# A change to a kernel

A Trainium2 kernel in Tile for eight cores. Each change is traced through the code before it is run; then its result is given, and at the end why.

## The inputs

From the reference program:

~~~python
D_MODEL = 1024
BATCH = 1
SEQ = 1024
DEPTH = 2
ROPE_THETA = 10000.0
QBLOCK = 128
NORM_EPS = 1e-6
NEG_INF = -1e30
MLA_HEADS = 8
MLA_Q_LORA = 384
MLA_KV_LORA = 256
MLA_NOPE = 64
MLA_ROPE = 32
MLA_V = 64
SWA_HEADS = 8
SWA_KV_HEADS = 2
SWA_HD = 64
SWA_WINDOW = 128
DIFF_HEADS = 4
DIFF_HD = 64
FOX_HEADS = 8
FOX_HD = 64
FORGET_BIAS_MEAN = 3.0
EVEN_WIDTH = MLA_HEADS * MLA_V + SWA_HEADS * SWA_HD
ODD_WIDTH = DIFF_HEADS * 2 * DIFF_HD + FOX_HEADS * FOX_HD
EVEN_SPLITS = [MLA_Q_LORA, MLA_KV_LORA, MLA_ROPE, SWA_HEADS * SWA_HD,
               SWA_KV_HEADS * SWA_HD, SWA_KV_HEADS * SWA_HD, EVEN_WIDTH]
ODD_SPLITS = [DIFF_HEADS * 2 * DIFF_HD, DIFF_HEADS * 2 * DIFF_HD, DIFF_HEADS * 2 * DIFF_HD,
              FOX_HEADS * FOX_HD, FOX_HEADS * FOX_HD, FOX_HEADS * FOX_HD, FOX_HEADS, ODD_WIDTH]
EVEN_IN = sum(EVEN_SPLITS)
ODD_IN = sum(ODD_SPLITS)
kernel_name = 'hybrid_mla_swa_diff_fox_block'
_drawn_inputs = setup_float32
def setup_float32(seed: int = 0) -> dict:
    key = jax.random.key(0)
    ks = jax.random.split(key, 20)
    n_even = (DEPTH + 1) // 2
    n_odd = DEPTH // 2
    def nrm(k, shape, std):
        return std * jax.random.normal(k, shape, jnp.float32)
    return {
        'x': nrm(ks[0], (BATCH, SEQ, D_MODEL), 1.0),
        'c': nrm(ks[1], (BATCH, D_MODEL), 1.0),
        'w_ada': nrm(ks[2], (DEPTH, D_MODEL, 3 * D_MODEL), 0.5 * D_MODEL ** -0.5),
        'b_ada': nrm(ks[3], (DEPTH, 3 * D_MODEL), 0.01),
        'g_pre': 1.0 + nrm(ks[4], (DEPTH, D_MODEL), 0.02),
        'g_post': 1.0 + nrm(ks[5], (DEPTH, D_MODEL), 0.02),
        'ev_w_in': nrm(ks[6], (n_even, D_MODEL, EVEN_IN), D_MODEL ** -0.5),
        'ev_q_norm': 1.0 + nrm(ks[7], (n_even, MLA_Q_LORA), 0.02),
        'ev_kv_norm': 1.0 + nrm(ks[8], (n_even, MLA_KV_LORA), 0.02),
        'ev_w_uq': nrm(ks[9], (n_even, MLA_Q_LORA, MLA_HEADS * (MLA_NOPE + MLA_ROPE)), MLA_Q_LORA ** -0.5),
        'ev_w_ukv': nrm(ks[10], (n_even, MLA_KV_LORA, MLA_HEADS * (MLA_NOPE + MLA_V)), MLA_KV_LORA ** -0.5),
        'ev_sinks': nrm(ks[11], (n_even, SWA_HEADS), 0.5),
        'ev_w_out': nrm(ks[12], (n_even, EVEN_WIDTH, D_MODEL), EVEN_WIDTH ** -0.5),
        'od_w_in': nrm(ks[13], (n_odd, D_MODEL, ODD_IN), D_MODEL ** -0.5),
        'od_forget_bias': FORGET_BIAS_MEAN + nrm(ks[14], (n_odd, FOX_HEADS), 0.5),
        'od_lambda': nrm(ks[15], (n_odd, 4, DIFF_HD), 0.1),
        'od_subln': 1.0 + nrm(ks[16], (n_odd, 2 * DIFF_HD), 0.02),
        'od_w_out': nrm(ks[17], (n_odd, ODD_WIDTH, D_MODEL), ODD_WIDTH ** -0.5),
    }
def setup_float32(seed=0):
    import zlib
    import numpy as np
    out = dict(_drawn_inputs(seed))
    spreads = {}
    factors = {'b_ada': 3.006,
     'g_pre': 5.278,
     'g_post': 6.526,
     'ev_q_norm': 8.0,
     'ev_kv_norm': 8.0,
     'ev_sinks': 8.0,
     'od_subln': 8.0}
    for name, (base, spread) in spreads.items():
        noise = np.random.default_rng([zlib.crc32(name.encode()), seed]).standard_normal(out[name].shape)
        drawn = base * np.exp(spread * noise) if base else spread * noise
        out[name] = __import__('jax').numpy.asarray(drawn.astype(out[name].dtype))
    for name, factor in factors.items():
        out[name] = (out[name] * factor).astype(out[name].dtype)
    return out
def setup_inputs():
    return {k: jnp.asarray(v).astype(jnp.bfloat16) for k, v in setup_float32(0).items()}
~~~

## The kernel

This version passes the check below. Parts that the changes do not touch are left out, as marked.

~~~python
import math
import numpy as np
import ml_dtypes
from concourse import mybir
import concourse.bass as bass
from concourse.replica_groups import get_cc_xor_peer_info
BF = mybir.dt.bfloat16
F16 = mybir.dt.float16
F32 = mybir.dt.float32
AX = mybir.AxisListType
ALU = mybir.AluOpType
ACTF = mybir.ActivationFunctionType
GROUPS = [list(range(8))]
SEQ = 1024
NEG = -1e30
# ... lines 16 to 24 left out
def _rope(dim):
    inv = 1.0 / (10000.0 ** (np.arange(0, dim, 2, dtype=np.float32) / dim))
    ang = np.arange(SEQ, dtype=np.float32)[:, None] * inv[None, :].astype(np.float32)
    c, s = np.cos(ang).astype(np.float32), np.sin(ang).astype(np.float32)
    return np.concatenate([c, c], 1), np.concatenate([-s, s], 1)
def _tables():
# ... lines 31 to 45 stand in the diff
        def __init__(self, kind):
            self.kind, self.users, self.held = kind, [], False
    class Task:
        pass
    def __init__(self, caps, idle=None):
        self.caps, self.idle, self.tasks, self.base = caps, idle, [], 0.0
    def slot(self, kind):
        return Plan.Slot(kind)
    def add(self, eng, dur, fn, deps=(), use=(), at=0.0, bias=0.0):
        t = Plan.Task()
        t.eng, t.dur, t.fn, t.at, t.bias = eng, dur, fn, at, bias
        t.base = self.base
        t.deps = [d for d in deps if d is not None]
        t.use, t.start, t.end, t.succ = list(use), None, None, []
        t.n = len(self.tasks)
        for h in t.use:
            h.users.append(t)
        for d in t.deps:
            d.succ.append(t)
        self.tasks.append(t)
        return t
    def run(self):
        for t in reversed(self.tasks):
            t.prio = t.dur + max([u.prio + (HOP if u.eng != t.eng else 0.02) for u in t.succ] + [t.bias])
# ... lines 70 to 72 left out
        while left:
# ... lines 74 to 87 left out
            if not best:
                raise RuntimeError("plan is stuck: " + str([(t.eng, t.n, [u.kind for u in t.use]) for t in left if all(d.end is not None for d in t.deps)]) + str({k: len(v) for k, v in pools.items()}))
# ... lines 90 to 93 left out
            for h in t.use:
# ... lines 95 to 98 left out
                if all(u.end is not None for u in h.users):
                    pools[h.kind].append(max(u.end for u in h.users) + HOP)
# ... lines 101 to 103 left out
        for t in order:
            if t.eng == "PE":
                gap = t.start - last if last is not None else 0.0
                if self.idle and gap > 0.7:
                    self.idle(int(gap * 0.6 / 0.24))
                last = t.end
            if t.fn:
                t.fn()
        print("PLAN", max(t.end for t in self.tasks), {e: round(sum(t.dur for t in self.tasks if t.eng == e), 1) for e in ("PE", "DVE", "ACT", "POOL")})
# ... lines 113 to 119 stand in the diff
    upper_d = nc.inline_tensor(upper_np)
    id8_d = nc.inline_tensor(np.eye(8, dtype=np.float32).astype(ml_dtypes.bfloat16))
    pid = nc.sync.partition_id()
    with tc.sbuf_pool(name="per", bufs=1) as per, tc.sbuf_pool(name="wk", bufs=2) as wk, \
            tc.psum_pool(name="ps", bufs=7) as psP, tc.psum_pool(name="psW", bufs=1) as psW, \
            nc.allow_low_precision(reason="fp16 operands"), \
            tc.manual_schedule():
        def P(shape, dt, name, tag=None):
            return per.tile(shape, dt, name=name, tag=tag or name)
        def W(shape, dt, tag, bufs=None):
            return wk.tile(shape, dt, tag=tag, name=tag, **({} if bufs is None else {"bufs": bufs}))
# ... lines 131 to 138 left out
        rF = P([128, 8, 324], F16, "rF")
# ... lines 140 to 143 left out
        xall = P([128, 8, 1024], BF, "xall")
        cw = P([8, 128], BF, "cw")
        S.dma_start(out=cw[:], in_=ins["c"].rearrange("b (k p) -> (b k) p", p=128))
        id8 = P([8, 8], BF, "id8")
        A.dma_start(out=id8[:], in_=id8_d[:])
        wada0 = P([128, 8, 384], BF, "wada0", "wada")
# ... lines 150 to 156 stand in the diff
        ident = P([128, 128], F16, "ident")
        S.dma_start(out=ident[:], in_=ident_d[:])
        S.dma_start(out=cb[:, 0:128], in_=cb_d[:, 0:128])
# ... lines 160 to 166 stand in the diff
        S.dma_start(out=w0[:, :, 0:384], in_=w0d[:, :, 0:384])
        wu = P([128, 4352], BF, "wu")
        wuq = wu[:, 0:2304].rearrange("p (k n) -> p k n", k=3)
        wukv = wu[:, 2304:4352].rearrange("p (k n) -> p k n", k=2)
        w0g = P([128, 8, 1024], BF, "w0g", "T3")
        wo0 = P([128, 8, 1024], BF, "wo0", "T4")
        wo0d = ins["ev_w_out"][0].rearrange("(k p) n -> p k n", p=128)
        w1d = ins["od_w_in"][0].rearrange("(k p) n -> p k n", p=128)
# ... lines 175 to 181 stand in the diff
        lamp = P([128, 256], BF, "lamp")
        subln = P([128, 128], BF, "subln")
        upper = P([128, 128], F16, "upper")
        warm = P([1, 1], F32, "warm")
        V.memset(warm[:], 0.0)
        A.activation(warm[:], warm[:], ACTF.Exp)
        mhalf = P([128, 8], F32, "mhalf")
        G.memset(mhalf[:], -0.5)
        sM = P([128, 8, 322], F16, "sM", "SA")
        sS = P([128, 8, 322], F16, "sS", "SB")
        wz = P([128, 512], BF, "wz")
# ... lines 193 to 195 left out
        G.memset(sM[:, :, 320:322], 1.0)
        G.memset(sS[:, :, 320:322], 1.0)
        def rsqrt(ss, n, tag, mul=None):
# ... lines 199 to 205 left out
            G.tensor_tensor(r[:], t[:], mhalf[:, 0:width], op=ALU.pow)
# ... lines 207 to 214 left out
        with cc_cm as cc:
# ... lines 216 to 224 left out
            def a2a(dst, src, parts=None):
                sem = sems.pop(0)
                inc = 0
                for p, a, b in parts or [(128, 0, dst.shape[2])]:
                    inc += cc.remote_dma_broadcast_einops(dst[0:p, :, a:b], src[0:p, :, a:b], remote_sem=sem,
                                                          rearrange="R p S f -> S p R f")
                cc.wait_inc(sem, inc, acquire=[dst[:]])
            def allgather(dst, src):
                sem = sems.pop(0)
                inc = cc.remote_dma_broadcast_einops(dst[:], src[:], remote_sem=sem, repeat="R p f -> S p R f")
                cc.wait_inc(sem, inc, acquire=[dst[:]])
# ... lines 236 to 254 left out
            def ada_send(l, dst, ps):
# ... lines 256 to 259 left out
                allgather(dst, m)
# ... lines 261 to 264 left out
            jk = W([128, 1024], BF, "junk", bufs=1)
            ssx = W([128, 2], F32, "ssx")
            A.activation(jk[:, 0:512], xo[:, 0:512], ACTF.Square, accum_out=ssx[:, 0:1])
            V.scalar_tensor_tensor(jk[:, 512:1024], xo[:, 512:1024], 1.0, xo[:, 512:1024], op0=ALU.mult, op1=ALU.mult, accum_out=ssx[:, 1:2])
            r0 = rsqrt([ssx[:, 0:1], ssx[:, 1:2]], 1024, "r0")
            bps = pF([128, 6], BF)
            T.transpose(bps[:], bv[:], id8[0:6, 0:6])
            V.tensor_copy(bcol[:], bps[:])
            mod_ready = ada_send(0, mod0, aps)
            wada1 = P([128, 8, 384], BF, "wada1", "wada")
            after(S.dma_start(out=w0[:, :, 384:672], in_=w0d[:, :, 384:672]), mod_ready)
            S.dma_start(out=latn[:, 0:384], in_=ins["ev_q_norm"][0:1, :].broadcast_to([128, 384]))
            S.dma_start(out=latn[:, 384:640], in_=ins["ev_kv_norm"][0:1, :].broadcast_to([128, 256]))
# ... lines 278 to 284 stand in the diff
            S.dma_start(out=fbias[:], in_=ins["od_forget_bias"][0:1, :].broadcast_to([128, 8]))
            S.dma_start(out=lamp[:], in_=ins["od_lambda"][0:1].rearrange("o a b -> o (a b)").broadcast_to([128, 256]))
            S.dma_start(out=subln[:], in_=ins["od_subln"][0:1, :].broadcast_to([128, 128]))
            S.dma_start(out=upper[:], in_=upper_d[:])
            sx = P([128, 1], F32, "sx")
            V.scalar_tensor_tensor(sx[:], ssx[:, 0:1], 1024 * EPS, ssx[:, 1:2], op0=ALU.add, op1=ALU.add)
            id32 = W([128, 128], F32, "gt", bufs=1)
            V.tensor_scalar(id32[:], ident[:], 32.0, None, op0=ALU.mult)
            gps = pO([128, 32], BF)
            T.transpose(gps[:], gv[:], identB[0:32, 0:32])
            V.tensor_copy(gcol[:], gps[:])
            warm_pe(8)
            dh = W([128, 128], F16, "dh", bufs=1)
            V.tensor_scalar(dh[:], id32[:], r0[:], None, op0=ALU.mult)
            dl = W([128, 128], F16, "dl", bufs=1)
            V.scalar_tensor_tensor(dl[:], id32[:], r0[:], dh[:], op0=ALU.mult, op1=ALU.subtract)
            xT = [pT([128, 4, 128]) for _ in range(2)]
# ... lines 302 to 308 stand in the diff
                V.scalar_tensor_tensor(a[:], modf[:, 8:16], 1.0, gcol[:, 8 * l:8 + 8 * l], op0=ALU.add, op1=ALU.mult)
                h = P([128, 8, 128], F16, f"h{l}", "HT")
                for n in range(4):
                    V.tensor_scalar(h[:, n, :], src[0][:, n, :], a[:, n:n + 1], modf[:, n:n + 1], op0=ALU.mult, op1=ALU.add)
                    k = 4 + n
                    A.activation(h[:, k, :], src[1][:, n, :], ACTF.Identity, scale=a[:, k:k + 1], bias=modf[:, k:k + 1])
# ... lines 315 to 318 left out
            def proj(ps, lhs, w, a, b, order=None):
                n = w.shape[1]
                order = order or list(range(n))
                for k in order:
                    T.matmul(ps, lhs[:, k, :], w[:, k, a:b], start=(k == order[0]), stop=(k == order[-1]))
            def rope(out, src, H, D, cos, sin, tag):
                h2 = D // 2
                t1 = W([128, H, D], F32, "r1" + tag, bufs=1)
                t2 = W([128, H, D], F32, "r2" + tag, bufs=1)
                V.tensor_tensor(t2[:, :, 0:h2], src[:, :, h2:D], sin[:, 0:h2].unsqueeze(1).broadcast_to([128, H, h2]), op=ALU.mult)
                V.tensor_tensor(t2[:, :, h2:D], src[:, :, 0:h2], sin[:, h2:D].unsqueeze(1).broadcast_to([128, H, h2]), op=ALU.mult)
                V.tensor_tensor(t1[:], src, cos.unsqueeze(1).broadcast_to([128, H, D]), op=ALU.mult)
                V.tensor_tensor(out, t1[:], t2[:], op=ALU.add)
            def rope16(out, src, H, cos, sin, tag):
                z = W([128, H, 64], F16, "rz" + tag, bufs=2)
                A.activation(z[:], src, ACTF.Identity)
                def rotate():
                    t1 = W([128, H, 64], F16, "r1" + tag, bufs=1)
                    t2 = W([128, H, 64], F16, "r2" + tag, bufs=1)
                    V.tensor_tensor(t2[:, :, 0:32], z[:, :, 32:64], sin[:, 0:32].unsqueeze(1).broadcast_to([128, H, 32]), op=ALU.mult)
                    V.tensor_tensor(t2[:, :, 32:64], z[:, :, 0:32], sin[:, 32:64].unsqueeze(1).broadcast_to([128, H, 32]), op=ALU.mult)
                    V.tensor_tensor(t1[:], z[:], cos.unsqueeze(1).broadcast_to([128, H, 64]), op=ALU.mult)
# ... lines 341 to 353 stand in the diff
            lat = W([128, 640], F16, "lat", bufs=1)
            V.scalar_tensor_tensor(lat[:, 0:384], zc[:], rq[:], latn[:, 0:384], op0=ALU.mult, op1=ALU.mult)
            rkv = rsqrt([ssl[:, 1:2]], 256, "rkv", 16.0)
            krr = W([128, 1, 32], F16, "krr")
            rope(krr[:], zk[:, 256:288].rearrange("p (h d) -> p h d", h=1), 1, 32, c32, s32, "k32")
# ... lines 359 to 361 left out
            for k in range(3):
                T.transpose(tq[:, k, :], lat[:, k * 128:(k + 1) * 128], ident[:])
            A.activation(latT[:, 0:3, :], tq[:], ACTF.Identity)
            krp = pO([128, 128])
            T.matmul(krp[64:96, :], krr[:, 0, :], ident[:], start=True, stop=True)
            krT = W([96, 128], F16, "krT", bufs=1)
            V.tensor_copy(krT[64:96, :], krp[64:96, :])
            G.tensor_copy(sM[64:96, :, 128:256], krT[64:96, :].unsqueeze(1).broadcast_to([32, 8, 128]))
            tkv = pT([128, 2, 128], F16)
            for k in (3, 4):
                T.transpose(tkv[:, k - 3, :], lat[:, k * 128:(k + 1) * 128], ident[:])
            A.activation(latT[:, 3:5, :], tkv[:], ACTF.Identity)
# ... lines 374 to 379 left out
            for k in range(3):
                T.matmul(uqn[:], latT[:, k, :], wq4[:, k, :, 0:64], start=(k == 0), stop=(k == 2))
            qt = P([128, 8, 96], F16, "qt")
            rope(qt[:, :, 64:96], uqr[:], 8, 32, cq32, sq32, "q32")
            A.activation(qt[:, :, 0:64], uqn[:], ACTF.Copy, scale=96 ** -0.5)
            kTp = [pS([64, 4, 128]) for _ in range(2)]
            def kT_mm(g):
                for h in range(4):
                    for k in range(2):
                        T.matmul(kTp[g][:, h, :], wkv4[:, k, 4 * g + h, 0:64], latT[:, 3 + k, :], start=(k == 0), stop=(k == 1))
            kT_mm(0)
            A.activation(sM[0:64, 0:4, 128:256], kTp[0][:], ACTF.Identity)
            uv = pO([128, 8, 64])
            for k in range(2):
                T.matmul(uv[:], latT[:, 3 + k, :], wkv4[:, k, :, 64:128], start=(k == 0), stop=(k == 1))
            kT_mm(1)
            A.activation(sM[:, :, 256:320], uv[:], ACTF.Identity)
            V.tensor_copy(sM[0:64, 4:8, 128:256], kTp[1][:])
            for g in range(2):
                qtp = pT([128, 4, 128], F16)
                for h in range(4):
                    T.transpose(qtp[0:96, h, :], qt[:, 4 * g + h, :], ident[:])
                dst = sM[0:96, 4 * g:4 * g + 4, 0:128]
                if g == 0:
# ... lines 404 to 414 stand in the diff
            def tiled(pieces):
                tiles = []
                for p in sorted(pieces, key=lambda p: -len(p[2])):
                    for t in tiles:
                        if sum(len(q[2]) for q in t) + len(p[2]) <= 4:
                            t.append(p)
                            break
                    else:
                        tiles.append([p])
                return tiles
            class Att:
                def __init__(self, r, arow, naug, qaug, voff, dv, window, emit):
                    self.r, self.arow, self.naug = r, arow, naug
                    self.qaug, self.voff, self.dv, self.window, self.emit = qaug, voff, dv, window, emit
                    self.se, self.p = {}, {}
                def keys(self, i):
# ... lines 431 to 438 stand in the diff
                        for b in range(0, len(js), 4):
                            pieces.append((i, b // 4, js[b:b + 4]))
                    done = []
                    def one(tile):
# ... lines 443 to 513 stand in the diff
                def pv(self, pl, blocks, done):
                    m, dv, i0 = len(blocks), self.dv, blocks[0]
                    h, bx = pl.slot("ps"), {}
                    ks = {(i, j) for i in blocks for j in self.keys(i)}
                    mine = [d for d in done if d[0] & ks]
                    def mm():
                        bx["op"] = op = pS([128, m, dv + 1])
                        for n, i in enumerate(blocks):
                            js = self.keys(i)
                            for j in js:
                                T.matmul(op[:, n, :], self.p[i, j], self.r[:, j, self.voff:self.voff + dv + 1],
                                         start=(j == js[0]), stop=(j == js[-1]))
                    def ev():
                        op = bx["op"]
                        den = op[:, :, dv]
                        if self.window:
                            d = W([128, 4], F32, "den", bufs=4)
                            V.tensor_tensor(d[:, 0:m], den, self.se[i0][:, 0:m], op=ALU.add)
                            den = d[:, 0:m]
                        rec = W([128, 4], F32, "rec", bufs=8)
                        V.reciprocal(rec[:, 0:m], den)
                        V.tensor_tensor(self.emit[:, i0:i0 + m, :], op[:, :, 0:dv],
                                        rec[:, 0:m].unsqueeze(2).broadcast_to([128, m, dv]), op=ALU.mult)
                    t = pl.add("PE", len(ks) * (0.034 if dv < 100 else 0.066), mm, [d[2] for d in mine], [h] + [d[1] for d in mine])
                    return pl.add("DVE", 0.2 + (0.2 if self.window else 0.0) + 0.00105 * m * dv, ev, [t, self.sdep if self.window else None], [h])
                def build(self, pl, groups, deps, step, base=0.0):
# ... lines 540 to 546 stand in the diff
                    return outs_
            def group_T(pl, blocks, emits, deps):
                h, bx = pl.slot("ps"), {}
                def mm():
                    bx["t"] = t = pS([128, len(blocks), 128], F16)
                    for n, src in enumerate(blocks):
                        T.transpose(t[:, n, :], src, ident[:])
                t = pl.add("PE", 0.066 * len(blocks), mm, deps, [h])
                return [pl.add(e, d, lambda f=f: f(bx["t"]), [t], [h]) for e, d, f in emits]
            def project(pl, lhs, w, a, b, deps, at=0.0, parts=4, order=None, shape=None, bias=0.0):
# ... lines 557 to 559 left out
                def mm(p):
                    if p == 0:
                        bx["z"] = pS(shape or [128, b - a])
                    for k in ks[p * per_:(p + 1) * per_]:
                        T.matmul(bx["z"][:], lhs[:, k, :], w[:, k, a:b], start=(k == ks[0]), stop=(k == ks[-1]))
                t = None
                for p in range(parts):
                    t = pl.add("PE", max(0.000514 * (b - a), 0.03) * per_, lambda p=p: mm(p), deps + [t], [h], at=at, bias=bias)
                return t, h, bx
            def gate(pl, sg, lhs, w, c, deps, at):
                t, h, bx = project(pl, lhs, w, c, c + 512, deps, at)
# ... lines 571 to 575 left out
                return pl.add("DVE", 0.62, lambda: V.scalar_tensor_tensor(sg[:, c:c + 512], bx["t"][:], 1.0, bx["z"][:], op0=ALU.add, op1=ALU.mult), [t], [h, hg])
            def gate_row(pl, l, deps):
# ... lines 578 to 587 left out
                for b in range(2):
                    h = pl.slot("ps")
                    def mm(b=b):
# ... lines 591 to 596 left out
            def out_half(pl, og, ogT, wo, c0, ogs, ys, first, at, t=None):
                evs = []
                for n in range(2):
                    k = c0 + 2 * n
                    e = ("ACT", 0.27) if n == 0 else ("DVE", 0.2)
                    f = (lambda t, k=k: A.activation(ogT[:, k:k + 2, :], t[:], ACTF.Identity)) if n == 0 else (lambda t, k=k: V.tensor_copy(ogT[:, k:k + 2, :], t[:]))
                    evs += group_T(pl, [og[:, (k + q) * 128:(k + q + 1) * 128] for q in range(2)], [(*e, f)], [ogs[n]])
                h, bx = ys
                for y in range(2):
                    for n in range(2):
                        def mm(y=y, n=n):
                            if y not in bx:
                                bx[y] = pS([128, 512])
                            for q in range(2):
                                k = c0 + 2 * n + q
                                T.matmul(bx[y][:], ogT[:, k, :], wo[:, k, y * 512:(y + 1) * 512],
                                         start=(first and n == 0 and q == 0), stop=(not first and n == 1 and q == 1))
                        t = pl.add("PE", 0.53, mm, [evs[n], t], [h[y]], at=at)
                return t
            qaM = P([128, 8, 1], F16, "qaM")
            qaS = P([128, 8, 1], F16, "qaS")
            osM = P([128, 8, 64], F16, "osM")
            osS = P([128, 8, 64], F16, "osS")
            sg0 = P([128, 1024], F16, "sg0", "SG")
# ... lines 621 to 626 stand in the diff
            def rope_task(t, h, bx, out, H, c_, s_, tag, src):
                ev = {}
                def a_():
                    ev["rot"] = rope16(out, src(), H, c_, s_, tag)
                t = pl.add("ACT", 0.5 if H == 8 else 0.16, a_, [t], [h])
                return pl.add("DVE", 1.1 if H == 8 else 0.5, lambda: ev["rot"](), [t])
            t, hq, bq = project(pl, h0, w0, 672, 1184, [], parts=1)
            tq_ = rope_task(t, hq, bq, zrq[:], 8, cQ, sQ, "s64", lambda: bq["z"][:].rearrange("p (h d) -> p h d", h=8))
            t, hk, bk = project(pl, h0, w0, 1184, 1440, [], parts=1)
            tk_ = rope_task(t, hk, bk, zrk[:], 2, cK, sK, "k64", lambda: bk["z"][:, 0:128].rearrange("p (h d) -> p h d", h=2))
            done = [pl.add("ACT", 0.48, lambda: box.__setitem__("s_ready", A.activation(
                sS[:, :, 256:320].rearrange("p (g a) d -> p g a d", g=2),
                bk["z"][:, 128:256].rearrange("p (g d) -> p g d", g=2).unsqueeze(2).broadcast_to([128, 2, 4, 64]), ACTF.Identity)), [t], [hk])]
            for g in range(2):
                def q_ev(e, eng, g=g):
                    def run(tp):
                        dst, src = half[:, 2 * g:2 * g + 2, e, 0:128], tp[64 * e:64 * e + 64]
                        box["s_ready"] = A.activation(dst, src, ACTF.Identity)
                    return run
                eng = "ACT"
                done += group_T(pl, [zrq[:, 4 * g + 2 * b:4 * g + 2 * b + 2, :].rearrange("p h d -> p (h d)") for b in range(2)],
                                [(eng, 0.27, q_ev(e, eng)) for e in range(2)], [tq_])
            done += group_T(pl, [zrk[:].rearrange("p h d -> p (h d)")], [
                ("ACT", 0.48, lambda tp, g=g: box.__setitem__("s_ready", A.activation(
                    sS[0:64, 4 * g:4 * g + 4, 128:256], tp[g * 64:(g + 1) * 64].broadcast_to([64, 4, 128]), ACTF.Identity))) for g in range(2)], [tk_])
            def sent_swa():
                a2a(rS, sS, [(64, 0, 256), (128, 256, 322)])
                after(S.dma_start(out=wada1[:], in_=ins["w_ada"][1].rearrange("(k p) n -> p k n", p=128)), cc.last_trigger)
                S.dma_start(out=wo0[:, 0:4, :], in_=wo0d[:, 0:4, :])
                S.dma_start(out=wo0[:, 4:8, :], in_=wo0d[:, 4:8, :])
            def clear(r_, a, b):
                G.memset(r_[64:128, a:b, 0:256], 0.0)
# ... lines 659 to 665 stand in the diff
            pl.base = 0.0
            m_in = pl.add("LINK", 2.6, None)
            for r_ in (rD, rF):
                for q in (0, 4):
                    pl.add("POOL", 1.1, lambda r_=r_, q=q: clear(r_, q, q + 4), [s_in])
            mla = Att(rM, 96, 1, qaM, 256, 64, False, osM)
# ... lines 672 to 674 left out
            def sent_m():
                a2a(oM, osM)
                after(S.dma_start(out=w1qk[:, :, 0:512], in_=w1d[:, :, 0:512]), cc.last_trigger)
            def sent_s():
                a2a(oS, osS)
                after(S.dma_start(out=w1qk[:, :, 512:1024], in_=w1d[:, :, 512:1024]), cc.last_trigger)
                box["w1v"] = w1v = P([128, 8, 1024], BF, "w1v", "T3")
                S.dma_start(out=w1v[:, :, 0:512], in_=w1d[:, :, 1024:1536])
                for c in range(0, 1024, 512):
                    S.dma_start(out=w1f[:, :, c:c + 512], in_=w1d[:, :, 1536 + c:2048 + c])
                S.dma_start(out=wff[:], in_=w1d[:, :, 3072:3080])
                S.dma_start(out=w1v[:, :, 512:1024], in_=w1d[:, :, 2560:3072])
            m_out = pl.add("POOL", 1.4, sent_m, om)
# ... lines 688 to 699 left out
            m1, mtmp = P([128, 3], F32, "modme1"), P([128, 3], F32, "adat1")
# ... lines 701 to 758 left out
            G.tensor_tensor(r1[:], s1_[:], mhalf[:, 0:1], op=ALU.pow)
# ... lines 760 to 763 left out
            kaug = P([128, 8, 3], F16, "kaug")
            G.memset(kaug[:], 1.0)
            ones16 = P([128, 128], F16, "ones16")
            G.memset(ones16[:], 1.0)
            econst = P([128, 8], F32, "econst")
            G.memset(econst[:], math.e)
            qaF = P([128, 8, 3], F16, "qaF")
            G.memset(qaF[:], 1.0)
            sublc = P([128, 128], F32, "sublc")
            G.tensor_scalar(sublc[:], subln[:], 0.5 * (1.0 - LAM_INIT) * 128 ** 0.5, None, op0=ALU.mult)
# ... lines 774 to 776 left out
            for b in range(2):
                sl = slice(b * 512, (b + 1) * 512)
                if b == 0:
                    V.tensor_scalar(xh[:, sl], x1[:, sl], r1[:], 32.0, op0=ALU.mult, op1=ALU.mult)
                else:
                    A.activation(xh[:, sl], x1[:, sl], ACTF.Copy, scale=r32[:])
# ... lines 783 to 788 stand in the diff
            sF2 = sF[0:64].rearrange("p (b e) f -> p b e f", e=2)
            d_done = []
            def keep(name, x):
                box[name] = x
            for n, (c_, s_) in enumerate(((cQ, sQ), (cK, sK))):
                t, h, bx = project(pl, h1, w1qk, n * 512, (n + 1) * 512, [], order=KO, parts=1)
                zr = W([128, 8, 64], F16, "zr", bufs=2)
                t = rope_task(t, h, bx, zr[:], 8, c_, s_, "s64", lambda bx=bx: bx["z"][:].rearrange("p (h d) -> p h d", h=8))
                for g in range(2):
                    def ev(e, eng, g=g, n=n):
                        def run(tp):
                            dst, src = sD2[:, 2 * g:2 * g + 2, e, n * 128:(n + 1) * 128], tp[64 * e:64 * e + 64]
                            keep("d_ready", A.activation(dst, src, ACTF.Identity)) if eng == "ACT" else V.tensor_copy(dst, src)
                        return run
                    eng = "ACT" if g == 0 else "DVE"
# ... lines 804 to 806 left out
            t = pl.add("ACT", 0.48, lambda: A.activation(sv4[:, :, 0, 256:384], bd["z"][:].rearrange("p (h d) -> p h d", h=4), ACTF.Identity), [t], [h])
            d_done.append(pl.add("POOL", 0.55, lambda: G.tensor_copy(sv4[:, :, 1, 256:384], sv4[:, :, 0, 256:384]), [t]))
            def sent_d():
                a2a(rD, sD, [(64, 0, 256), (128, 256, 386)])
                for c in range(0, 1024, 512):
                    after(S.dma_start(out=w1g[:, :, c:c + 512], in_=w1d[:, :, 3080 + c:3592 + c]), cc.last_trigger)
            d_in = pl.add("POOL", 2.6, sent_d, d_done, bias=10.0)
            f_done = []
            for n in range(2):
                h, bx = pl.slot("ps"), {}
                t = None
                for b in range(4):
                    def mm(b=b, n=n, bx=bx):
# ... lines 820 to 835 left out
            def f_ln():
                A.activation(fl[:], fe[:], ACTF.Ln, bias=1.0)
                A.activation(warm[:], warm[:], ACTF.Tanh)
            def f_split():
                V.tensor_tensor(lf[:], fmn[:], fl[:], op=ALU.subtract)
                V.tensor_copy(sF[:, :, 322], lf[:])
                V.tensor_tensor(sF[:, :, 323], lf[:], sF[:, :, 322], op=ALU.subtract)
            t = pl.add("DVE", 0.25, f_abs, [t], [hf])
            t = pl.add("POOL", 1.8, lambda: G.tensor_tensor(fe[:], econst[:], fab[:], op=ALU.pow), [t])
            t_ln = t = pl.add("ACT", 1.5, f_ln, [t])
            f_done.append(pl.add("DVE", 0.3, f_split, [t]))
            t, h, bv_ = project(pl, h1, w1v, 512, 1024, [])
            f_done.append(pl.add("ACT", 0.48, lambda: keep("f_ready", A.activation(
                sF[:, :, 256:320], bv_["z"][:].rearrange("p (h d) -> p h d", h=8), ACTF.Identity)), [t], [h]))
            def sent_f():
                a2a(rF, sF, [(64, 0, 256), (128, 256, 324)])
                for k in range(0, 8, 4):
                    after(S.dma_start(out=wo1[:, k:k + 4, :], in_=wo1d[:, k:k + 4, :]), cc.last_trigger)
            f_in = pl.add("POOL", 2.4, sent_f, f_done + [d_in])
            hs, bs = pl.slot("ps"), {}
            def fs_mm():
                bs["f"] = fps = pS([128, 8])
                for n in range(2):
                    T.matmul(fps[:], upper[:], rF[:, :, 322 + n], start=(n == 0), stop=False)
                for i in range(7):
# ... lines 861 to 868 stand in the diff
            for b in range(2):
                h = pl.slot("ps")
                def fr_mm(b=b):
                    bs[b] = kap = pS([128, 4, 128])
                    for j in range(4):
                        T.matmul(kap[64:67, j, :], kaug[:, 4 * b + j, :], ident[:], start=True, stop=True)
                t2 = pl.add("PE", 0.27, fr_mm, [t], [h])
                k_in.append(pl.add("ACT", 0.48, lambda b=b: A.activation(rF[64:67, 4 * b:4 * b + 4, 128:256], bs[b][64:67], ACTF.Identity), [t2], [h]))
# ... lines 877 to 885 left out
            fox = Att(rF, 64, 3, qaF, 256, 64, False, osF)
            odn = dif.build(pl, [LOW, TOP, MID], [d_in, t_ln], 2, 4.0)
            ofx = fox.build(pl, [LOW, TOP, MID], [f_in] + k_in, 4)
            d_out = pl.add("POOL", 1.8, lambda: a2a(oD, osD), odn, bias=2.0)
# ... lines 890 to 902 left out
            t_lam = pl.add("DVE", 0.13, lambda: V.tensor_scalar(nlam[:], bs["le"][:, 1:2], bs["le"][:, 0:1], -LAM_INIT, op0=ALU.subtract, op1=ALU.add), [t])
            t_sgd = pl.add("POOL", 1.2, lambda: G.tensor_tensor(
                sgd[:], sg1[:, 0:512].rearrange("p (h d) -> p h d", h=4), sublc[:].unsqueeze(1).broadcast_to([128, 4, 128]), op=ALU.mult), [sg_ev[0]])
# ... lines 906 to 940 left out
            for arm in tc.SwitchCoreId([mybir.EngineType.Pool], n=128):
                rank = arm.logical % 8
                for sl, sem in zip(cols, recv):
                    if rank:
                        peer = get_cc_xor_peer_info(arm.logical, rank)
                        cc.remote_dma(xall[:, rank, sl], xall[:, 0, sl], remote_sem=sem, pid=peer.peer_pid,
# ... lines 947 to 955 left out
~~~

## The check

Each version is built for the chip and then run in the instruction-level simulator with its race detector on. The run must end, and the outputs must be finite and agree with the reference within bounds. A version can fail by a data race, a semaphore race, a deadlock, NaN or inf, wrong values, a read of memory that it has not written, or a refusal by the build. The simulator fills memory that was never written with NaN and refuses most reads of bytes that still belong to an earlier tile. Tile gives a tile its slot at its first write; tiles of one tag take their slots in the order in which the code first writes them, while other ready work may be reordered; a deadlock over slots is found when the kernel is built. The race detector takes semaphore waits and drains, with what follows from them, as order. Queue order serves between TensorE's matmuls and transposes, except in the row-tile case below; on another engine it does not order a compute instruction's write after an earlier compute instruction's read, whatever the distance. It also counts as data races, when nothing orders them, two engines on one PSUM bank and 32-partition quadrant, reads included; two matmuls from different row tiles of one tiling mode into one bank and quadrant; and two Pool instructions in which different Q7 cores both read or both write the same 16 partitions, the cores being counted from each operand's start partition. A wait on an engine's compute instruction covers its earlier compute instructions. Most reads of SBUF or PSUM bytes last written under another tensor's name are refused, padding included.

## Change 1, to the kernel above

~~~diff
--- before.py
+++ after.py
@@ -31,15 +31,17 @@
     c64, s64 = _rope(64)
     c32, s32 = _rope(32)
     sc = np.float32(96 ** -0.5)
-    trig = np.concatenate([c64, s64, c64 * 0.125, s64 * 0.125, c32, s32, c32 * sc, s32 * sc], 1).astype(np.float32)
+    trig16 = np.concatenate([c64, s64, c64 * 0.125, s64 * 0.125], 1).astype(np.float16)
+    trig = np.concatenate([c32, s32, c32 * sc, s32 * sc], 1).astype(np.float32)
     q = np.arange(128)[:, None]
     k = np.arange(128)[None, :]
     own = np.where(k <= q, 0.0, NEG).astype(np.float32)
     prv = np.where(k > q, 0.0, NEG).astype(np.float32)
-    cb = np.concatenate([np.eye(128, dtype=np.float32), prv, own, prv.T, own.T], 1).astype(ml_dtypes.bfloat16)
+    zero = np.zeros((128, 384), np.float32)
+    cb = np.concatenate([np.eye(128, dtype=np.float32), zero, own, prv, own, prv.T, own.T], 1).astype(ml_dtypes.bfloat16)
     ident = np.eye(128, dtype=np.float16)
     upper = np.triu(np.ones((128, 128), np.float16))
-    return trig, cb, ident, upper
+    return trig16, trig, cb, ident, upper
 HOP = 0.2
 class Plan:
     class Slot:
@@ -113,7 +115,8 @@
 def kernel(tc, ins, outs):
     nc = tc.nc
     V, A, G, T, S = nc.vector, nc.scalar, nc.gpsimd, nc.tensor, nc.sync
-    trig_np, cb_np, ident_np, upper_np = _tables()
+    trig16_np, trig_np, cb_np, ident_np, upper_np = _tables()
+    trig16_d = nc.inline_tensor(trig16_np)
     trig_d = nc.inline_tensor(trig_np)
     cb_d = nc.inline_tensor(cb_np)
     ident_d = nc.inline_tensor(ident_np)
@@ -150,7 +153,7 @@
         S.dma_start(out=wada0[:], in_=ins["w_ada"][0].rearrange("(k p) n -> p k n", p=128))
         bv = P([6, 128], BF, "bv")
         G.dma_start(out=bv[:], in_=ins["b_ada"].rearrange("l (k p) -> (l k) p", p=128))
-        cb = P([128, 640], BF, "cb")
+        cb = P([128, 1152], BF, "cb")
         identB = cb[:, 0:128]
         xo = P([128, 1024], BF, "xo")
         S.dma_start(out=xo[:], in_=ins["x"][0][bass.ds(pid * 128, 128), :])
@@ -160,7 +163,8 @@
         gv = P([32, 128], BF, "gv")
         S.dma_start(out=gv[0:16, :], in_=ins["g_pre"].rearrange("l (k p) -> (l k) p", p=128))
         S.dma_start(out=gv[16:32, :], in_=ins["g_post"].rearrange("l (k p) -> (l k) p", p=128))
-        trig = P([128, 384], F32, "trig")
+        trig = P([128, 128], F32, "trig")
+        trig16 = P([128, 256], F16, "trig16")
         latn = P([128, 640], BF, "latn")
         w0 = P([128, 8, 1440], BF, "w0", "T1")
         w0d = ins["ev_w_in"][0].rearrange("(k p) n -> p k n", p=128)
@@ -175,7 +179,6 @@
         w1qk = P([128, 8, 1024], BF, "w1qk")
         wff = P([128, 8, 8], BF, "wff")
         w1f = xall
-        nsk = P([128, 1], F32, "nsk")
         sinkb = P([128, 1], BF, "sinkb")
         sinkf = P([128, 1], F32, "sinkf")
         fbias = P([128, 8], BF, "fbias")
@@ -278,7 +281,8 @@
             S.dma_start(out=trig[:], in_=trig_d[bass.ds(pid * 128, 128), :])
             S.dma_start(out=wuq, in_=ins["ev_w_uq"][0].rearrange("(k p) n -> p k n", p=128))
             S.dma_start(out=wukv, in_=ins["ev_w_ukv"][0].rearrange("(k p) n -> p k n", p=128))
-            S.dma_start(out=cb[:, 128:640], in_=cb_d[:, 128:640])
+            S.dma_start(out=cb[:, 128:1152], in_=cb_d[:, 128:1152])
+            S.dma_start(out=trig16[:], in_=trig16_d[bass.ds(pid * 128, 128), :])
             S.dma_start(out=w0[:, :, 672:1184], in_=w0d[:, :, 672:1184])
             S.dma_start(out=w0[:, :, 1184:1440], in_=w0d[:, :, 1184:1440])
             S.dma_start(out=sinkb[:], in_=ins["ev_sinks"][0:1, bass.ds(pid, 1)].broadcast_to([128, 1]))
@@ -302,7 +306,8 @@
             for k in range(8):
                 T.matmul(xT[k // 4][:, k % 4, :], xo[:, k * 128:(k + 1) * 128], dh[:], start=True, stop=False)
                 T.matmul(xT[k // 4][:, k % 4, :], xo[:, k * 128:(k + 1) * 128], dl[:], start=False, stop=True)
-            trig16 = P([128, 256], F16, "trig16")
+            nident = P([128, 128], F16, "nident")
+            G.tensor_scalar(nident[:], ident[:], -1.0, None, op0=ALU.mult)
             def modulated(l, src, mod):
                 modf = mod[:].rearrange("p r c -> p (r c)")
                 a = P([128, 8], F32, f"a{l}")
@@ -341,13 +346,13 @@
                     V.tensor_tensor(out, t1[:], t2[:], op=ALU.add)
                 return rotate
             cK, sK, cQ, sQ = (trig16[:, i * 64:(i + 1) * 64] for i in range(4))
-            c32, s32, cq32, sq32 = (trig[:, 256 + i * 32:288 + i * 32] for i in range(4))
+            c32, s32, cq32, sq32 = (trig[:, i * 32:32 + i * 32] for i in range(4))
             zc = pS([128, 384])
             proj(zc[:], h0, w0, 0, 384, KO)
             zk = pS([128, 288])
             proj(zk[:], h0, w0, 384, 672, KO)
             ssl = W([128, 2], F32, "ssl")
-            jkl = W([128, 384], BF, "junkl", bufs=1)
+            jkl = W([128, 1024], BF, "junk", bufs=1)
             A.activation(jkl[:, 0:384], zc[:], ACTF.Square, accum_out=ssl[:, 0:1])
             rq = rsqrt([ssl[:, 0:1]], 384, "rq", 384 ** 0.5)
             A.activation(jkl[:, 0:256], zk[:, 0:256], ACTF.Square, accum_out=ssl[:, 1:2])
@@ -404,11 +409,9 @@
                     m_ready = A.activation(dst, qtp[0:96], ACTF.Identity)
                 else:
                     V.tensor_copy(dst, qtp[0:96])
-            G.tensor_copy(trig16[:], trig[:, 0:256])
             a2a(rM, sM, [(96, 0, 256), (128, 256, 322)])
             after(S.dma_start(out=w0g[:, :, 0:512], in_=w0d[:, :, 1440:1952]), m_ready)
             S.dma_start(out=w0g[:, :, 512:1024], in_=w0d[:, :, 1952:2464])
-            V.tensor_scalar(nsk[:], sinkb[:], -1.0, None, op0=ALU.mult)
             V.tensor_copy(sinkf[:], sinkb[:])
             zrq = W([128, 8, 64], F16, "zr", bufs=2)
             zrk = W([128, 2, 64], F16, "zrk", bufs=1)
@@ -431,8 +434,7 @@
                     return list(range(max(i - 1, 0) if self.window else 0, i + 1))
                 def scores(self, pl, blocks, deps):
                     i0, m = blocks[0], len(blocks)
-                    wide = not self.window and len(self.keys(blocks[-1])) > 4
-                    red = W([128, 4], F32, "red", bufs=10)
+                    red = W([128, 8], F32, "red", bufs=10)
                     pieces = []
                     for i in blocks:
                         js = self.keys(i)
@@ -443,71 +445,82 @@
                         h, h2, bx = pl.slot("ps"), pl.slot("s"), {}
                         def mm():
                             bx["t"] = t = pS([128, 512])
-                            o, todo = 0, []
+                            o = 0
                             for i, c, js in tile:
                                 w = len(js) * 128
-                                diag = js[-1] == i
-                                T.matmul(t[:, o:o + w], self.r[:, i, 0:128], self.r[:, js[0]:js[-1] + 1, 128:256],
-                                         start=True, stop=not diag)
-                                if diag:
-                                    mw = 256 if self.window and len(js) == 2 else 128
-                                    T.matmul(t[:, o + w - mw:o + w], identB, cb[:, 384 - mw:384], start=False, stop=True)
-                                todo.append((i - i0 + c * m, o, w, 1))
+                                T.matmul(t[:, o:o + w], self.r[:, i, 0:128], self.r[:, js[0]:js[-1] + 1, 128:256], start=True, stop=True)
                                 o += w
-                            if len(todo) == 2 and todo[0][2] == todo[1][2] and todo[1][0] == todo[0][0] + 1:
-                                todo = [(todo[0][0], 0, o, 2)]
-                            bx["todo"] = todo
                         def rd():
-                            for n, o, w, m2 in bx["todo"]:
-                                direct = not (wide or self.window)
-                                dst = self.qaug[:, i0 + n:i0 + n + m2, 0] if direct else red[:, n:n + m2]
-                                V.tensor_reduce(dst, bx["t"][:, o:o + w].rearrange("p (m k) -> p m k", m=m2), axis=AX.X, op=ALU.max, negate=True)
+                            o = 0
+                            for i, c, js in tile:
+                                w = len(js) * 128
+                                src = bx["t"][:, o:o + w]
+                                if js[-1] == i:
+                                    m1 = 896 if self.window and len(js) == 2 else 640
+                                    V.tensor_tensor_reduce(mj[:, 0:w], src, cb[:, m1 - w:m1], 1.0, red[:, 4 + i - i0:5 + i - i0] if c else NEG,
+                                                           op0=ALU.add, op1=ALU.max, accum_out=red[:, i - i0:i - i0 + 1])
+                                else:
+                                    V.tensor_reduce(red[:, 4 + i - i0:5 + i - i0], src, axis=AX.X, op=ALU.max)
+                                o += w
                         nk = sum(len(p[2]) for p in tile)
-                        a = pl.add("PE", 0.066 * nk + 0.07 * len(tile), mm, deps, [h, h2])
-                        done.append(pl.add("DVE", 0.135 * nk + 0.07 * len(tile), rd, [a], [h, h2]))
+                        a = pl.add("PE", 0.066 * nk, mm, deps, [h, h2])
+                        done.append(pl.add("DVE", 0.135 * nk + 0.07 * len(tile), rd, [a] + (done if any(p[1] for p in tile) else []), [h, h2]))
                     for tile in tiled(pieces):
                         one(tile)
-                    if self.window:
-                        return pl.add("DVE", 0.07, lambda: V.tensor_tensor(self.qaug[:, i0:i0 + m, 0], red[:, 0:m], nsk[:].broadcast_to([128, m]), op=ALU.min), done)
-                    if wide:
-                        return pl.add("DVE", 0.07, lambda: V.tensor_tensor(self.qaug[:, i0:i0 + m, 0], red[:, 0:m], red[:, m:2 * m], op=ALU.min), done)
-                    return pl.add("DVE", 0.01, None, done)
+                    def comb():
+                        dst = self.qaug[:, i0:i0 + m, 0]
+                        if self.window:
+                            V.tensor_tensor(dst, red[:, 0:m], sinkf[:].broadcast_to([128, m]), op=ALU.max)
+                        else:
+                            V.tensor_copy(dst, red[:, 0:m])
+                    return pl.add("DVE", 0.07, comb, done)
                 def row(self, pl, blocks, dep):
                     a, b, i0, m = self.arow, self.arow + self.naug, blocks[0], len(blocks)
                     h, bx = pl.slot("ps"), {}
                     def mm():
                         bx["t"] = t = pS([128, 512])
                         for n, i in enumerate(blocks):
-                            T.matmul(t[a:b, n * 128:(n + 1) * 128], self.qaug[:, i, :], ident[:], start=True, stop=True)
+                            T.matmul(t[a:b, n * 128:(n + 1) * 128], self.qaug[:, i, :], nident[:], start=True, stop=True)
                     def ev():
                         A.activation(self.r[a:b, i0:i0 + m, 0:128], bx["t"][a:b, 0:m * 128].rearrange("p (m q) -> p m q", m=m), ACTF.Identity)
                     def se():
                         self.se[i0] = W([128, 4], F32, "se", bufs=2)
-                        A.activation(self.se[i0][:, 0:m], self.qaug[:, i0:i0 + m, 0], ACTF.Exp, bias=sinkf[:])
+                        A.activation(self.se[i0][:, 0:m], self.qaug[:, i0:i0 + m, 0], ACTF.Exp, scale=-1.0, bias=sinkf[:])
                     t = pl.add("PE", 0.07 * m, mm, [dep], [h])
                     t = pl.add("ACT", 0.06 + 0.105 * m, ev, [t], [h])
                     self.sdep = pl.add("ACT", 0.19, se, [dep]) if self.window else None
                     return t
-                def st(self, pl, blocks, dep):
+                def st(self, pl, blocks, dep, late):
                     ks = [(i, j) for i in blocks for j in self.keys(i)]
                     done = []
                     def one(part):
                         h, h2, hp, bx = pl.slot("ps"), pl.slot("t"), pl.slot("pe"), {}
+                        masked = [(n, i != j) for n, (i, j) in enumerate(part) if self.window or i == j]
                         def mm():
                             bx["t"] = t = pS([128, 4, 128])
                             for n, (i, j) in enumerate(part):
-                                mask = 512 if j == i else 384 if self.window else None
-                                T.matmul(t[:, n, :], self.r[:, j, 128:256], self.r[:, i, 0:128], start=True, stop=mask is None)
-                                if mask is not None:
-                                    T.matmul(t[:, n, :], identB, cb[:, mask:mask + 128], start=False, stop=True)
+                                mask = late and (n, i != j) in masked
+                                T.matmul(t[:, n, :], self.r[:, j, 128:256], self.r[:, i, 0:128], start=True, stop=not mask)
+                                if mask:
+                                    m1 = 1024 if j == i else 896
+                                    T.matmul(t[:, n, :], identB, cb[:, m1:m1 + 128], start=False, stop=True)
                         def ex():
-                            p = W([128, 4, 128], BF, "pe", bufs=7)
+                            bx["p"] = p = W([128, 4, 128], BF, "pe", bufs=7)
                             A.activation(p[:, 0:len(part), :], bx["t"][:, 0:len(part), :], ACTF.Exp)
                             for n, key in enumerate(part):
                                 self.p[key] = p[:, n, :]
-                        masks = sum(1 for i, j in part if self.window or i == j)
-                        t = pl.add("PE", 0.066 * (len(part) + masks), mm, [dep], [h, h2, hp])
-                        done.append((set(part), hp, pl.add("ACT", 0.06 + 0.105 * len(part), ex, [t], [h, h2, hp])))
+                        def sel():
+                            for n, prev in masked:
+                                d = bx["p"][:, n, :]
+                                if prev:
+                                    G.affine_select(d, d, [[-1, 128]], ALU.is_gt, 0.0, base=0, channel_multiplier=1)
+                                else:
+                                    G.affine_select(d, d, [[1, 128]], ALU.is_ge, 0.0, base=0, channel_multiplier=-1)
+                        t = pl.add("PE", 0.066 * (len(part) + (len(masked) if late else 0)), mm, [dep], [h, h2, hp])
+                        t = pl.add("ACT", 0.06 + 0.105 * len(part), ex, [t], [h, h2, hp])
+                        if masked and not late:
+                            t = pl.add("POOL", 0.25 * len(masked), sel, [t], [hp])
+                        done.append((set(part), hp, t))
                     for b in range(0, len(ks), 4):
                         one(ks[b:b + 4])
                     return done
@@ -540,7 +553,7 @@
                     outs_ = []
                     for n, g in enumerate(groups):
                         pl.base = base + 2.0 * (len(groups) - 1 - n)
-                        ex = self.st(pl, g, self.row(pl, g, self.scores(pl, g, deps)))
+                        ex = self.st(pl, g, self.row(pl, g, self.scores(pl, g, deps)), g is groups[-1])
                         for b in range(0, len(g), step):
                             outs_.append(self.pv(pl, g[b:b + step], ex))
                     pl.base = 0.0
@@ -621,6 +634,7 @@
             og0 = P([128, 1024], F16, "og0", "OG")
             ogT0 = P([128, 8, 128], F16, "ogT0", "OGT")
             box = {}
+            mj = W([128, 1024], BF, "junk", bufs=1)
             pl = Plan({"ps": 7, "pe": 7, "gt": 1, "s": 3, "t": 2}, warm_pe)
             half = sS[0:64].rearrange("p (b e) f -> p b e f", e=2)
             pl.base = 6.0
@@ -659,7 +673,7 @@
                 if r_ is not rF:
                     G.memset(r_[64:65, a:b, 128:256], 1.0)
                 else:
-                    G.memset(rF[64:67, a:b, 0:128], 1.0)
+                    G.memset(rF[64:67, a:b, 0:128], -1.0)
                     G.memset(rF[64:65, a:b, 0:128], 0.0)
             t_clear = [pl.add("POOL", 1.5, lambda q=q: clear(rS, q, q + 4), bias=12.0) for q in (0, 4)]
             s_in = pl.add("POOL", 2.4, sent_swa, done, bias=8.0)
@@ -783,6 +797,7 @@
                 for k in range(4 * b, 4 * b + 4):
                     T.transpose(xhT[b][:, k % 4, :], xh[:, k * 128:(k + 1) * 128], ident[:])
             h1, modf1 = modulated(1, xhT, mod1)
+            mj = W([128, 1024], BF, "junk", bufs=1)
             pl = Plan({"ps": 7, "pe": 7, "gt": 1, "s": 3, "t": 2}, warm_pe)
             sD2 = sD[0:64].rearrange("p (b e) f -> p b e f", e=2)
             sv4 = sD[:].rearrange("p (h e) f -> p h e f", e=2)
@@ -861,8 +876,8 @@
                     for n in range(2):
                         T.matmul(fps[:, i + 1:8], ones16[:], rF[:, i, 322 + n:323 + n].broadcast_to([128, 7 - i]), start=False, stop=(i == 6 and n == 1))
             def fs_ev():
-                V.tensor_scalar(kaug[:, :, 1], bs["f"][:], -1.0, None, op0=ALU.mult)
-                V.scalar_tensor_tensor(kaug[:, :, 2], bs["f"][:], -1.0, kaug[:, :, 1], op0=ALU.mult, op1=ALU.subtract)
+                V.tensor_copy(kaug[:, :, 1], bs["f"][:])
+                V.tensor_tensor(kaug[:, :, 2], bs["f"][:], kaug[:, :, 1], op=ALU.subtract)
             t = pl.add("PE", 0.4, fs_mm, [f_in], [hs])
             t = pl.add("DVE", 0.28, fs_ev, [t], [hs])
             k_in = []
~~~

### Trace

**Step 1, the diff by hunk.**
- `_tables`: `trig16` becomes its own fp16 table, `trig` shrinks to 128 columns, `cb` grows to 1152.
- `cb` and `trig` tiles and DMAs resized; `trig16`'s tile moved up and given a DMA; `nsk` removed.
- New `nident` (Pool, -1 times `ident`).
- `jkl` and two `mj` tiles use tag `junk`, one slot.
- `scores`: mask matmuls removed, `tensor_tensor_reduce` added; `red` is [128, 8]; `comb` writes the positive maximum.
- `row` multiplies by `nident`; `se` takes `scale=-1.0`.
- `st`: mask by matmul only when `late`; otherwise Exp first, then `affine_select` on Pool.
- `rF[64:67]` memset and `kaug` columns 1 and 2 change sign.

**Step 2, table columns.** `cb` holds eye 0:128, zero 128:512, own 512:640, prv 640:768, own 768:896, prv.T 896:1024, own.T 1024:1152. With `m1 = 640` and w = 128 the slice is 512:640, own alone. With w = 512 it is 128:640, three zero blocks and then own. With the window and two keys, 640:896 is prv, own. The late masks at 1024 and 896 are own.T and prv.T. `trig16` is cK, sK, cQ, sQ at 64 each, and `trig[:, i * 32:32 + i * 32]` matches four groups of 32. All slices agree.

**Step 3, who writes the moved names.** Does `trig16` have a writer before `rope16` reads it? `S.dma_start(out=trig16[:], in_=trig16_d[...])` writes all 256 columns, fp16 to fp16, so no cast is needed on the sync queue. The removed Pool copy was its only printed earlier writer. `nident` is written by Pool from `ident`, which a DMA filled. `nsk` has no printed user left. `sinkf` still comes from `V.tensor_copy(sinkf[:], sinkb[:])`.

**Step 4, the one `junk` slot.** `jk` is written by ACT and DVE, then `jkl` by ACT, then `mj` by DVE. Nothing shown reads any of them as data, and first writes come in code order. The second `mj` is bound before the second `Plan`. Lines between the two plans are left out, so other users of `junk` there are unseen. No printed line uses an older `junk` tile after a newer one. Space: `cb` gains 1024 bytes per partition, `trig` loses 1024, `junkl` loses 768, `nident` adds 256; growth is small.

**Step 5, the running maximum.** Is `red[:, 4 + i - i0]` written before it serves as initial value? For i = 0, keys [0], c = 0, diagonal: initial `NEG`, result in `red[:, 0]`. For a non-window i = 4: piece c = 0, keys 0 to 3, takes the else branch and writes `red[:, 4 + i - i0]`; piece c = 1, keys [4], uses it. For i = 7 both pieces have four keys; the stable sort keeps c = 0 first. The c = 1 task takes `done` as dependencies, evaluated before its own append, so the earlier read-out is in it. Every i has exactly one diagonal piece, hence `red[:, 0:m]` is full when `comb` reads it. The operands are one PSUM tensor and one SBUF tensor, which the Trainium skill's PSUM page allows for VectorE: it limits an instruction to one tensor input from PSUM.

**Step 6, signs.** `qaug` now holds +max; `nident` gives -max in the row, as before. `se` is exp(-max + sink), as before. For fox, `qaF` columns 1 and 2 are 1.0, so the rows become -1, -1; `kaug` carries +F high and +F low, and the product is -F as before. Before `row` runs, the rows are 0, -1, -1 by the two memsets, which gives the same -F in the scores. Consistent.

**Step 7, the post-Exp mask geometry.** The tile is keys on partitions, queries on the free axis. Own: pattern [[1, 128]], multiplier -1, keeps q - k >= 0. Previous: -q + k > 0. Both match the tables. `sel` is a Pool task behind the ACT task, and `pv` depends on `d[2]`, now the Pool task; `hp` is held through `pv`. In and out are the same 128 partitions starting at 0, so each Q7 core keeps its own 16. No race is seen.

**Step 8, what Exp sees without the mask.** Is the exponent bounded when the mask comes afterwards? The row maximum is taken over permitted keys only: `cb` adds NEG to the others in `scores`. In `st`, with `late` false, the diagonal matmul has `stop=not mask` and no mask follows; then `A.activation(p..., bx["t"]..., ACTF.Exp)` runs over future keys too. Those keys can lie above the maximum, so the exponent can be positive. fp32 and bf16 overflow near exp(88.7).

Fox, block 0, query 0: the exponent for key k is about s(0,k) - s(0,0) - (F_k - F_0). F is a running sum of log forget values, all negative, so -(F_k - F_0) grows with k. `g_pre` is scaled by 5.278, so the normalised input has a spread near 5 and the forget logits have a spread near 5 around the bias. The bias is not in `factors`, so its mean stays 3. The mean of -log(sigmoid) is then about 1, so key 127 carries about +130 from forgetting alone.

The fox and diff calls use `[LOW, TOP, MID]`; only MID is `late`. Whichever blocks LOW holds, fox diagonals outside the last group meet this growth in their first rows.

**Step 9, the other layer.** `ev_q_norm` and `ev_kv_norm` are scaled by 8, so MLA q and k have spread near 8; the 64 nope dimensions times 96^-0.5 give a score spread near 50. Query 0 of block 0 has one permitted key against 127 future ones; the largest future score is often more than 88 above it. MLA's group order is in left-out lines, so only fox is certain here. SWA's window blocks, spread near 28, can reach the limit as well.

**Step 10, does the select undo it?** `affine_select` fills 0.0 at those places, so `pv` would receive finite numbers if the select picks rather than multiplies. The infinity still stands in `pe` between the Exp and the select. The Trainium skill's ScalarE page gives exp of +Inf as +Inf and names no finite ceiling for large inputs. The earlier text added -1e30 before every Exp, so no such value arose there.

**Step 11, weighing.** Tables, signs, dependencies, slots and the select's geometry close. What remains is the Exp over unmasked future keys, met on every schedule in the groups that are not last. The forecast is an infinity on the way, in the `pe` tile. The doubt is whether an infinity overwritten before use is counted; if it is not, the version would likely pass.

Verdict before the run: it produces NaN or inf (chance of passing: 36 in 100).

### Result

The version produced NaN or inf.

~~~text
concourse.bass_interp.WorkerFailure: Worker process crashed during simulation: 1 (exit code 1), 2 (exit code 1), 3 (exit code 1), 4 (exit code 1), 5 (exit code 1), 6 (exit code 1), 7 (exit code 1), 8 (exit code 1)
Worker 1 raised bass_rust.NonfiniteError: dt.float32@b_533_set:[[512, 128], [1, 512]]_acted has 58 nonfinite elements, 0.0885009765625%
(The other workers' errors are in this exception's `raised`, and on stderr.)
~~~

## Trying a fix

Steps 8 to 10 found it: worker 1's 58 nonfinite elements are in a float32 activation result of 128 by 512, the shape of `st`'s Exp tile. A repair can bound the exponent between the matmuls and Exp; a cap of 80 leaves the later selects on Pool.

~~~diff
--- before.py
+++ after.py
@@ -507,4 +507,6 @@
                         def ex():
                             bx["p"] = p = W([128, 4, 128], BF, "pe", bufs=7)
+                            if masked and not late:
+                                V.tensor_scalar(bx["t"][:, 0:len(part), :], bx["t"][:, 0:len(part), :], 80.0, None, op0=ALU.min)
                             A.activation(p[:, 0:len(part), :], bx["t"][:, 0:len(part), :], ACTF.Exp)
                             for n, key in enumerate(part):
~~~

Exp of 80 is about 5.5e34, finite in fp32 and bf16, and permitted exponents lie near or below zero, so the cap leaves them alone. The select then writes zeros. The cap writes fp32 PSUM in place and needs no new tile or plan task, so slot counts stay. Tile orders PE, DVE and ACT on that bank. What remains is a fault in `tensor_tensor_reduce` or `affine_select` that the stop may have hidden. Chance of passing: 82 in 100.

The patched version passed the check.

The run confirms that a cap before `st`'s early Exps removes the nonfinite values (the patched version was not run on a chip). It does not show which layer overflowed, nor test any other hunk alone. The patch cures the fault and keeps the Pool selects. It gives up a direct step from PE to ACT: those Exps now wait for a DVE pass over PSUM, which the `pl.add` costs do not count.

## Why change 1 failed

The deciding rule is that an activation's result must be finite even where it is later replaced. It comes from the message; the check only lists NaN or inf among the faults. Before the change, `if mask is not None` sent -1e30 into PSUM ahead of the Exp, at the same places that `scores` keeps out of the row maximum.

On a chip, only the checker objects: `affine_select` puts 0.0 over those places before `pv` reads them (not run).

The trace in hindsight. Step 8 decided it, with Step 10 following the infinity up to the select. Two statements are false. Step 4's "growth is small" has the wrong sign: its own figures, 1024 - 1024 - 768 + 256, come to a fall of 512 bytes per partition. The other is Step 10's "added -1e30 before every Exp". The earlier `st` added it only where `mask is not None`, that is diagonal blocks and the window's previous block; full off-diagonal blocks and the `se` Exp got none. The result settles Step 11's doubt: an infinity in an activation's result that is overwritten before use still counts. Fox was singled out in Step 8, MLA and SWA were offered in Step 9, and the patched version, which caps the early masked Exps of every attention, diff included, does not tell them apart. Step 9 leaned on left-out lines for MLA's groups, Step 4 for other `junk` users. Step 10's "if the select picks rather than multiplies" is unsettled by any run: the patched version gives the select finite numbers, for which both would yield zero.

To carry over. Where a mask is moved from before an Exp to after it, check whether the subtracted row maximum covers the masked places; if it covers only permitted keys, bound the largest exponent with the scaled inputs.
